# Two-layer decoder forward pass with cross-attention and split float32 matrix products

A Trainium2 kernel in raw Bass, and a series of changes to it. Each change is traced through the code, then its result is given.

Weights arrive in halves in `w_raw`; the scalar engine copies them into `w_hi`, and the vector engine, or GpSimd for some halves, puts the remainder in `w_lo`. The tensor engine forms each product of a projection from three matmuls (hi·hi, hi·lo, lo·hi): projections accumulate in banks 0 to 3 of `ps`, `down` in all eight, and the banks from `WORK` = 4 up take transposed activations, which become `act_hi` through `round_transposes` and `act_lo` through `rest_transposes`. The function `turn`, which the scalar and vector engines both have, closes an output projection: it scales and squares the last banks, updates `xres`, normalizes it for the next stage and evacuates that stage's transposes, row tile 0 before row tile 1. The engines are ordered against each other by counting semaphores such as `bank_free`, `work_full`, `hi_ev`, `y_scaled`, `x_done` and `w_used`, whose targets come from the counts in `plan` and `hi_ev_at` or, as for `y_scaled` and `x_done`, from running counters.

## The inputs

The reference program's inputs, by name, type and shape:

~~~text
x: float32 [1, 256, 2048]
mem: float32 [1, 256, 2048]
norms: float32 [2, 6, 2048]
mem_norm: float32 [2048]
even_w_in: float32 [1, 2048, 4096]
pool_w: float32 [1, 4, 256, 256]
pool_scale: float32 [1, 1024]
even_w_out: float32 [1, 2048, 2048]
odd_w_in: float32 [1, 2048, 6160]
gla_gate_w: float32 [1, 16, 1024]
gla_gate_b: float32 [1, 1024]
gla_gnorm: float32 [1, 512]
odd_w_out: float32 [1, 2048, 2048]
xattn_wq: float32 [2, 2048, 2048]
xattn_wk: float32 [2, 2048, 2048]
xattn_wv: float32 [2, 2048, 2048]
xattn_wo: float32 [2, 2048, 2048]
ffn_w_gate: float32 [2, 2048, 5632]
ffn_w_up: float32 [2, 2048, 5632]
ffn_w_down: float32 [2, 5632, 2048]
~~~

## The kernel

This version passes the check below. Parts that the changes do not touch are left out, as marked.

~~~python
from contextlib import ExitStack
import concourse.bass as bass
from concourse import mybir
F32 = mybir.dt.float32
F32R = mybir.dt.float32r
ALU = mybir.AluOpType
ACT = mybir.ActivationFunctionType
AX_X = mybir.AxisListType.X
P = 128
NB = 512
EPS = 1e-6
MASKED = -1e4
CHUNK = 2048
W_SLOTS = 4
HALF = CHUNK // 2
RAW_SLOTS = 4
WORK = 4
def build(nc, x, mem, norms, mem_norm, even_w_in, pool_w, pool_scale, even_w_out, odd_w_in, gate_w,
          gate_b, gnorm, odd_w_out, wq, wk, wv, wo, w_gate, w_up, w_down, out):
    T, D = x.shape
    MT = T // P
    KT = D // P
    FF = w_gate.shape[2]
    FT = FF // P
    LAYERS = norms.shape[0]
    SBH, SBD = 4, 256
    SBW = SBH * SBD
    GH, GK, GV, CH = 4, 256, 512, 64
    NCH = T // CH
    RANK = gate_w.shape[0]
    XH, XD = 4, D // 4
    assert (T, D, MT, KT, LAYERS) == (256, 2048, 2, 16, 2) and FF % NB == 0
    plan = {}
    at = {"a": 0, "c": 0, "u": 0, "r": 0, "rf": 0}
    def stage(name, quads=0, rounds=0, down=False):
        plan[name] = dict(at)
        at["a"] += quads + (1 if down else 0)
        at["c"] += 4 * quads + (FT if down else 0)
        at["u"] += quads // 2 + (1 if down else 0)
        at["r"] += rounds + (1 if down else 0)
        at["rf"] += rounds
# ... lines 42 to 76 left out
    CHUNKS = at["c"]
    NORMS = ["mem_norm"] + [f"{n}{l}" for l in range(LAYERS) for n in ("pre_mix", "pre_x", "pre_ff")]
    POSTS = [f"{n}{l}" for l in range(LAYERS) for n in ("mix_out", "x_out", "down")]
    def cut(w, s):
        return w.rearrange("(s k p) n -> s p k n", s=4, p=P)[s]
    with ExitStack() as ctx:
        cursor = [(nc.sbuf_base + 31) // 32 * 32]
        def place(name, shape, dt, offset):
            return nc.alloc_sbuf_tensor_at(name, [P] + shape, dt, offset=offset)
        def sb(name, shape, dt=F32):
            size = 4
            for n in shape:
                size *= n
            t = place(name, shape, dt, cursor[0])
            cursor[0] += (size + 31) // 32 * 32
            return t
        def sem(name):
            return ctx.enter_context(nc.semaphore(name))
        KB = 1024
# ... lines 96 to 159 left out
        ps = ctx.enter_context(nc.psum_tensor("ps", [P, 8, NB], F32))
        kv_dram = nc.dram_tensor("kv_scratch", (LAYERS, 2, P, KT * T), F32, kind="Internal").ap()
# ... lines 162 to 217 left out
        def stepper(eng, s):
            n = [0]
            def then(ins):
                n[0] += 1
                ins.then_inc(s, 1)
                eng.wait_ge(s, n[0])
            return then
        hi_ev_at, n_ev = {}, 0
        for name, banks in ([("mem_norm", 8), ("pre_mix0", 8), ("sb_pv", 4), ("pool_map", 8), ("pre_x0", 8),
                             ("x_pv0", 8), ("pre_ff0", 8), ("pre_mix1", 8), ("gla_t", 8), ("pre_x1", 8),
                             ("x_pv1", 8), ("pre_ff1", 8)]):
            hi_ev_at[name] = n_ev
            n_ev += banks
        block = ctx.enter_context(nc.Block())
        @block.sync
# ... lines 233 to 245 left out
            def pairs(name, w, n, col0=0):
                c0 = plan[name]["c"]
                with sp.Fori(0, n) as i:
                    for q in range(2):
                        for s in range(4):
                            src = cut(w, s)[:, :, bass.ds(i * (2 * NB) + (col0 + q * NB), NB)]
                            load(src, i * 8 + c0, 4 * q + s)
# ... lines 253 to 284 left out
            def load_gain(row):
                pool.dma_start(gain[:], row.partition_broadcast(P)).then_inc(gain_in, 16)
            def load_pre_gain(row):
                pool.dma_start(pre_gain[:], row.partition_broadcast(P)).then_inc(pre_gain_in, 16)
# ... lines 289 to 301 left out
            def roots(ms):
                for m in ms:
                    n_roots[0] += 1
                    pool.wait_ge(var_done, n_roots[0])
                    nc.gpsimd.tensor_tensor(rstd[:, m:m + 1], var[:, m:m + 1], half[:, 0:1], ALU.pow)\
                        .then_inc(rstd_done, 1)
            def turn_roots(c):
                for m in range(MT):
                    roots([m])
                    if m == 1:
                        lo_split(c, 2, (0,))
                    roots([m])
                    if m == 0:
                        lo_split(c, 1, (0, 1))
            def lo_split(c, s, halves):
                for h in halves:
                    part = slice(h * HALF, (h + 1) * HALF)
                    pool.wait_ge(hi_done, 2 * (c + s) + h + 1)
                    nc.gpsimd.tensor_tensor(w_lo[:, s, part], w_raw[:, (2 * s + h) % RAW_SLOTS, :],
                                            w_hi[:, s, part].bitcast(F32), ALU.subtract).then_inc(pool_lo, 1)
# ... lines 322 to 400 left out
        def _(act):
# ... lines 402 to 407 left out
            def split(c, s):
                act.wait_ge(w_used, c + (s + 1))
                for h in range(2):
                    slot = (2 * s + h) % RAW_SLOTS
                    act.wait_ge(raw_full[slot], c * 8 + (16 * ((2 * s + h) // RAW_SLOTS) + 16))
                    nc.scalar.activation(w_hi[:, s % W_SLOTS, h * HALF:(h + 1) * HALF], w_raw[:, slot, :],
                                         ACT.Copy).then_inc(hi_done, 1)
            def square_x(name, m, src=xres):
                nc.scalar.activation(y[:, m, :], src[:, m, :], ACT.Square, accum_out=ssq[:, m:m + 1])\
                    .then_inc(sq_done, 1)
            def round_transposes(name, m):
                pl = plan[name]
                for b in range(4):
                    act.wait_ge(work_full[WORK + b], pl["rf"] + m + 1)
                    nc.scalar.activation(
                        act_hi[:, 4 * b:4 * b + 4, m * P:(m + 1) * P],
                        ps[:, WORK + b, :].rearrange("p (k t) -> p k t", t=P), ACT.Copy).then_inc(hi_ev, 1)
            def pair(c, evac0, mid_pair, evac1, end_pair, after_first=None):
                split(c, 4)
                if after_first is not None:
                    after_first()
                split(c, 5)
                split(c, 6)
                evac0()
                split(c, 7)
                split(c, 8)
                mid_pair()
                split(c, 9)
                split(c, 10)
                evac1()
                end_pair()
                split(c, 11)
            nothing = lambda: None
            def take_m0(i, pl, q, dst, func=ACT.Copy, reuse=None):
                def run():
                    act.wait_ge(m0_done, i * 2 + (pl["a"] + q + 1))
                    if reuse is not None:
                        act.wait_ge(*reuse)
                    nc.scalar.activation(dst, ps[:, 2 * q, :], func).then_inc(bank_free[2 * q], 1)
                return run
            def transposed(name, dst, tile0=0):
                pl = plan[name]
                with act.Fori(0, 2) as i:
                    def take_t(q):
                        def run():
                            b = WORK + 2 * q
                            act.wait_ge(work_full[b], i + (pl["rf"] + 1))
                            nc.scalar.activation(dst[:, bass.ds(i * 8 + (tile0 + 4 * q), 2), :],
                                                 ps[:, b, :].rearrange("p (k t) -> p k t", t=T), ACT.Copy)\
                                .then_inc(bank_free[b], 1)
                        return run
                    def reuse(q):
                        return (work_full[WORK + 2 * q + 1], i + pl["rf"]) if pl["rf"] else None
                    pair(i * 8 + pl["c"],
                         take_m0(i, pl, 0, nat[:, 0, 0, :], reuse=reuse(0)), take_t(0),
                         take_m0(i, pl, 1, nat[:, 1, 0, :], reuse=reuse(1)), take_t(1))
            def natural(name, dst, pairs=None, mid=nothing, end=nothing):
                pl = plan[name]
                def one(i):
                    pair(i * 8 + pl["c"],
                         take_m0(i, pl, 0, dst[:, 0, bass.ds(i * (2 * NB), NB)]), mid,
                         take_m0(i, pl, 1, dst[:, 0, bass.ds(i * (2 * NB) + NB, NB)]), end)
                if pairs is None:
                    with act.Fori(0, 2) as i:
                        one(i)
                else:
                    for i in pairs:
                        one(i)
            banks_squared = [0]
            def square_banks(banks, m):
                for b, part in banks:
                    banks_squared[0] += 1
                    act.wait_ge(y_scaled, banks_squared[0])
                    bank = ps[:, b, :]
                    nc.scalar.activation(bank, bank, ACT.Square, accum_out=ssq_part[:, m, part:part + 1])\
                        .then_inc(bank_free[b], 1)
            xs_squared = [0]
            def turn(c, last, nxt):
                square_banks(last[0], 0)
                if c is not None:
                    split(c, 0)
                if nxt is not None:
                    act.wait_ge(x_done, xs_squared[0] + 1)
                    square_x(nxt, 0)
                    split(c, 1)
                in_work = last[1][0][0] >= WORK
                if nxt is not None and not in_work:
                    round_transposes(nxt, 0)
                square_banks(last[1], 1)
                if nxt is not None:
                    if in_work:
                        round_transposes(nxt, 0)
                    split(c, 2)
                    split(c, 3)
                    act.wait_ge(x_done, xs_squared[0] + 2)
                    square_x(nxt, 1)
                    round_transposes(nxt, 1)
                xs_squared[0] += 2
            def output(name, nxt):
                c = plan[name]["c"]
                pair(c, lambda: (square_banks([(0, 0)], 0), square_banks([(1, 0)], 1)), nothing,
                     lambda: (square_banks([(2, 1)], 0), square_banks([(3, 1)], 1)), nothing)
                for s in (12, 13, 14):
                    split(c, s)
                square_banks([(0, 2)], 0)
                square_banks([(1, 2)], 1)
                split(c, 15)
                turn(c + 16, ([(2, 3)], [(3, 3)]), nxt)
            def round_tiles(name, banks, first_tile, n_tiles, scale=None):
                pl = plan[name]
                for k, (b, rnd) in enumerate(banks):
                    act.wait_ge(work_full[b], pl["rf"] + rnd + 1)
                    if scale is None:
                        nc.scalar.activation(act_hi[:, first_tile + 2 * k:first_tile + 2 * k + 2, :],
                                             ps[:, b, :].rearrange("p (k t) -> p k t", t=T), ACT.Copy)\
                            .then_inc(hi_ev, 1)
                    else:
                        for j in range(2):
                            t = 2 * k + j
                            nc.scalar.activation(act_hi[:, first_tile + t, :], ps[:, b, j * T:(j + 1) * T],
                                                 ACT.Copy, scale=scale[:, t:t + 1]).then_inc(hi_ev, 1)
            act.wait_ge(mem_in[0], 16)
            square_x("mem_norm", 0, memx)
            split(0, 0)
            act.wait_ge(mem_in[1], 16)
            square_x("mem_norm", 1, memx)
            round_transposes("mem_norm", 0)
            split(0, 1)
            split(0, 2)
            split(0, 3)
            round_transposes("mem_norm", 1)
            act.wait_ge(x_in, 16)
            for m in range(MT):
                square_x("pre_mix0", m)
            for l in range(LAYERS):
                if l:
                    act.wait_ge(kv_out[2 * l - 2], 16)
                transposed(f"mk{l}", kx)
                pl = plan[f"mk{l}"]
                for b in range(WORK, 8):
                    act.wait_ge(bank_free[b], pl["r"] + 3)
                act.dma_start(kv_dram[l, 0], kx[:].rearrange("p k t -> p (k t)")).then_inc(kv_out[2 * l], 16)
                if l:
                    act.wait_ge(kv_out[2 * l - 1], 16)
                natural(f"mv{l}", vx)
                pl = plan[f"mv{l}"]
                for b in range(4):
                    act.wait_ge(bank_free[b], pl["u"] + 3)
                act.dma_start(kv_dram[l, 1], vx[:].rearrange("p m n -> p (m n)")).then_inc(kv_out[2 * l + 1], 16)
            for l in range(LAYERS):
                if l == 0:
                    for m in range(MT):
                        round_transposes("pre_mix0", m)
                    transposed("sb_qk", qk)
                    pl = plan["sb_z"]
                    for s_kv in kv_out:
                        act.wait_ge(s_kv, 16)
                    for h in range(SBH):
                        act.wait_ge(work_full[WORK + h], pl["rf"] + 1)
                        nc.scalar.activation(zs[:, h, :], ps[:, WORK + h, 0:384], ACT.Copy, scale=SBD ** -0.5)\
                            .then_inc(z_done, 1)
                        act.wait_ge(z_done, h + 1)
                        act.sem_inc(bank_free[WORK + h], 1)
                    act.wait_ge(z_masked, 2)
                    then(nc.scalar.activation(sp_t[:], zs[:], ACT.Abs))
                    then(nc.scalar.activation(sp_t[:], sp_t[:], ACT.Exp, scale=-1.0))
                    nc.scalar.activation(sp_t[:], sp_t[:], ACT.Ln, bias=1.0).then_inc(l_done, 1)
                    natural("sb_vu", vu, pairs=[0])
                    act.wait_ge(w_log, SBH)
# ... lines 577 to 587 left out
                else:
# ... lines 589 to 605 left out
                    def exp_state():
                        act.wait_ge(e_used, 1)
                        nc.scalar.activation(gla_e[:], gla_e[:], ACT.Exp, scale=s16).then_inc(e_done, 1)
                        nc.scalar.activation(dec[:], gb[:, :, :, CH - 1], ACT.Exp, scale=s16).then_inc(e_done, 1)
                    def exp_query():
                        act.wait_ge(e_used, 2)
                        nc.scalar.activation(gla_e[:], gb[:], ACT.Exp, scale=s16).then_inc(e_done, 1)
# ... lines 613 to 646 left out
                    for m in range(MT):
                        round_transposes("gla_t", m)
                output(f"mix_out{l}", f"pre_x{l}")
                transposed(f"xq{l}", qx)
# ... lines 651 to 666 left out
                round_tiles(f"x_pv{l}", [(WORK + k % 4, k // 4) for k in range(8)], 0, 16)
                output(f"x_out{l}", f"pre_ff{l}")
                pl = plan[f"gu{l}"]
                def silu(i):
                    def run():
                        for m in range(MT):
                            if m == 0:
                                act.wait_ge(m0_done, i * 2 + (pl["a"] + 1))
                            else:
                                act.wait_ge(w_used, i * 8 + (pl["c"] + 4 + W_SLOTS))
                            act.wait_ge(bank_free[2 + m], i + (pl["u"] + 1))
                            nc.scalar.activation(nat[:, 1, m, :], ps[:, m, :], ACT.Silu)\
                                .then_inc(bank_free[m], 1)
                    return run
                def take_mid(i, k=0):
                    def run():
                        for b in (4, 6):
                            act.wait_ge(work_full[b], i + (pl["rf"] + 1 - k))
                            nc.scalar.activation(mid[:, bass.ds(i * 4 + (b - WORK - 4 * k), 1), :],
                                                 ps[:, b:b + 1, 0:T], ACT.Copy).then_inc(bank_free[b], 1)
                    return run
                pair(pl["c"], silu(0), nothing, nothing, nothing)
                with act.Fori(1, FF // NB) as i:
                    pair(i * 8 + pl["c"], silu(i), nothing, nothing, nothing, take_mid(i, 1))
                take_mid(FF // NB - 1)()
                pu, pl = pl, plan[f"down{l}"]
                jit0 = l * FT
                for b in range(WORK, 8):
                    act.wait_ge(bank_free[b], pl["r"] + 1)
                def jit(i, s):
                    act.wait_ge(w_used, i * 4 + (pl["c"] + s - 4 + 1 + W_SLOTS))
                    nc.scalar.activation(act_hi[:, s % 4:s % 4 + 1, :], mid[:, bass.ds(i * 4 + s, 1), :],
                                         ACT.Copy).then_inc(jit_hi, 1)
                act.wait_ge(w_used, pl["c"] + W_SLOTS)
                for s in range(4):
                    nc.scalar.activation(act_hi[:, s, :], mid[:, s, :], ACT.Copy).then_inc(jit_hi, 1)
                with act.Fori(0, FT // 4 - 1) as i:
                    for s in range(4):
                        jit(i, s + 4)
                        split(i * 4 + pl["c"], s + 4)
                more = l < LAYERS - 1
                turn(pl["c"] + FT if more else None, [[(4 * m + n, n) for n in range(4)] for m in range(MT)],
                     f"pre_mix{l + 1}" if more else None)
        @block.vector
        def _(dve):
            then = stepper(dve, dve_step)
            def split(c, s, halves=(0, 1)):
                for h in halves:
                    part = slice(h * HALF, (h + 1) * HALF)
                    dve.wait_ge(hi_done, c * 2 + (2 * s + h + 1))
                    nc.vector.tensor_tensor(w_lo[:, s % W_SLOTS, part], w_raw[:, (2 * s + h) % RAW_SLOTS, :],
                                            w_hi[:, s % W_SLOTS, part].bitcast(F32), ALU.subtract)\
                        .then_inc(lo_done, 1)
            pool_halves = [0]
            def pool_split(n):
                pool_halves[0] += n
                dve.wait_ge(pool_lo, pool_halves[0])
                dve.sem_inc(lo_done, n)
            n_roots = [0]
            def root(m):
                nc.vector.tensor_scalar(var[:, m:m + 1], ssq[:, m:m + 1], 1.0 / D, EPS, ALU.mult, ALU.add)\
                    .then_inc(var_done, 1)
                n_roots[0] += 1
            def root_ready():
                dve.wait_ge(rstd_done, n_roots[0])
            gains = [0, 0]
            def gain_ready(kind=0):
                gains[kind] += 1
                dve.wait_ge((gain_in, pre_gain_in)[kind], 16 * gains[kind])
            def normed(m, src, g):
                nc.vector.scalar_tensor_tensor(out=y[:, m, :], in0=src[:, m, :], scalar=rstd[:, m:m + 1],
                                               in1=g[:], op0=ALU.mult, op1=ALU.mult).then_inc(h_done, 1)
            n_sq = [0]
            def x_root(m):
                n_sq[0] += 1
                dve.wait_ge(sq_done, n_sq[0])
                root(m)
            def rest_transposes(name, m, banks=range(4)):
                e0 = hi_ev_at[name]
                for b in banks:
                    dve.wait_ge(hi_ev, e0 + 4 * m + b + 1)
                    sl = (slice(None), slice(4 * b, 4 * b + 4), slice(m * P, (m + 1) * P))
                    nc.vector.tensor_tensor(act_lo[sl], ps[:, WORK + b, :].rearrange("p (k t) -> p k t", t=P),
                                            act_hi[sl].bitcast(F32), ALU.subtract)\
                        .then_inc(bank_free[WORK + b], 1)
            def pair(c, evac0, mid_pair, evac1, end_pair, after_first=None):
                split(c, 4)
                if after_first is not None:
                    after_first()
                split(c, 5)
                split(c, 6)
                evac0()
                split(c, 7)
                split(c, 8)
                mid_pair()
                split(c, 9)
                split(c, 10)
                evac1()
                end_pair()
                split(c, 11)
            nothing = lambda: None
            def take_m1(i, pl, q, dst, reuse=None):
                def run():
                    dve.wait_ge(w_used, i * 8 + (pl["c"] + 4 * q + 4 + W_SLOTS))
                    if reuse is not None:
                        dve.wait_ge(*reuse)
                    nc.vector.tensor_copy(dst, ps[:, 2 * q + 1, :]).then_inc(bank_free[2 * q + 1], 1)
                return run
            def transposed(name, dst):
                pl = plan[name]
                with dve.Fori(0, 2) as i:
                    def take_t(q):
                        def run():
                            b = WORK + 2 * q + 1
                            dve.wait_ge(work_full[b], i + (pl["rf"] + 1))
                            nc.vector.tensor_copy(dst[:, bass.ds(i * 8 + (4 * q + 2), 2), :],
                                                  ps[:, b, :].rearrange("p (k t) -> p k t", t=T))\
                                .then_inc(bank_free[b], 1)
                        return run
                    def reuse(q):
                        return (work_full[WORK + 2 * q + 1], i + pl["rf"]) if pl["rf"] else None
                    pair(i * 8 + pl["c"],
                         take_m1(i, pl, 0, nat[:, 0, 1, :], reuse(0)), take_t(0),
                         take_m1(i, pl, 1, nat[:, 1, 1, :], reuse(1)), take_t(1))
            def natural(name, dst, pairs=None, mid=nothing, end=nothing):
                pl = plan[name]
                def one(i):
                    pair(i * 8 + pl["c"],
                         take_m1(i, pl, 0, dst[:, 1, bass.ds(i * (2 * NB), NB)]), mid,
                         take_m1(i, pl, 1, dst[:, 1, bass.ds(i * (2 * NB) + NB, NB)]), end)
                if pairs is None:
                    with dve.Fori(0, 2) as i:
                        one(i)
                else:
                    for i in pairs:
                        one(i)
            def scale_bank(b, m, col):
                cols = slice(col, col + NB)
                nc.vector.tensor_tensor(y[:, m, cols], ps[:, b, :], gain[:, cols], ALU.mult).then_inc(y_scaled, 1)
            def x_update(m):
                nc.vector.scalar_tensor_tensor(out=xres[:, m, :], in0=y[:, m, :], scalar=rstd[:, m:m + 1],
                                               in1=xres[:, m, :], op0=ALU.mult, op1=ALU.add).then_inc(x_done, 1)
            def turn(c, last, ready, freed, nxt):
                def output_root(m, between=lambda: None):
                    dve.wait_ge(*ready[m])
                    for b, col in last[m]:
                        scale_bank(b, m, col)
                    between()
                    for f in freed[m]:
                        dve.wait_ge(*f)
                    then(nc.vector.tensor_reduce(ssq[:, m:m + 1], ssq_part[:, m, :], AX_X, ALU.add))
                    root(m)
                output_root(0)
                root_ready()
                x_update(0)
                if nxt is not None:
                    split(c, 0)
                    x_root(0)
                    root_ready()
                    gain_ready(1)
                    normed(0, xres, pre_gain)
                    pool_split(2)
                early = 2 if nxt is not None and last[1][0][0] < WORK else 0
                output_root(1, (lambda: rest_transposes(nxt, 0, range(early))) if early else (lambda: None))
                if nxt is not None:
                    rest_transposes(nxt, 0, range(early, 4))
                root_ready()
                x_update(1)
                if nxt is not None:
                    pool_split(1)
                    split(c, 2, (1,))
                    split(c, 3, (0,))
                    x_root(1)
                    split(c, 3, (1,))
                    root_ready()
                    normed(1, xres, pre_gain)
                    rest_transposes(nxt, 1)
            def output(name, nxt):
                pl = plan[name]
                c = pl["c"]
                gain_ready()
                def scale(i, q):
                    def run():
                        for m in range(MT):
                            if m == 0:
                                dve.wait_ge(m0_done, pl["a"] + 2 * i + q + 1)
                            else:
                                dve.wait_ge(w_used, c + 8 * i + 4 * q + 4 + W_SLOTS)
                            scale_bank(2 * q + m, m, (2 * i + q) * NB)
                    return run
                pair(c, scale(0, 0), nothing, scale(0, 1), nothing)
                for s in (12, 13, 14):
                    split(c, s)
                scale(1, 0)()
                split(c, 15)
                turn(c + 16, [[(2, 3 * NB)], [(3, 3 * NB)]],
                     [(m0_done, pl["a"] + 4), (w_used, c + 16 + W_SLOTS)],
                     [[(bank_free[m], pl["u"] + 3), (bank_free[2 + m], pl["u"] + 3)] for m in range(MT)], nxt)
            def rest_tiles(name, banks, first_tile, scale=None):
                e0 = hi_ev_at[name]
                for k, b in enumerate(banks):
                    if scale is None:
                        dve.wait_ge(hi_ev, e0 + k + 1)
                        sl = slice(first_tile + 2 * k, first_tile + 2 * k + 2)
                        nc.vector.tensor_tensor(act_lo[:, sl, :], ps[:, b, :].rearrange("p (k t) -> p k t", t=T),
                                                act_hi[:, sl, :].bitcast(F32), ALU.subtract)\
                            .then_inc(bank_free[b], 1)
                    else:
                        for j in range(2):
                            t = 2 * k + j
                            dve.wait_ge(hi_ev, e0 + 2 * k + 2)
                            ins = nc.vector.scalar_tensor_tensor(
                                out=act_lo[:, first_tile + t, :], in0=ps[:, b, j * T:(j + 1) * T],
                                scalar=scale[:, t:t + 1], in1=act_hi[:, first_tile + t, :].bitcast(F32),
                                op0=ALU.mult, op1=ALU.subtract)
                        ins.then_inc(bank_free[b], 1)
            gain_ready(1)
            x_root(0)
            root_ready()
            normed(0, memx, pre_gain)
            split(0, 0)
            rest_transposes("mem_norm", 0)
            x_root(1)
            split(0, 1)
            root_ready()
            normed(1, memx, pre_gain)
            split(0, 2)
            split(0, 3)
            rest_transposes("mem_norm", 1)
            gain_ready()
            for m in range(MT):
                x_root(m)
                root_ready()
                normed(m, xres, gain)
            for l in range(LAYERS):
                if l:
                    dve.wait_ge(kv_out[2 * l - 2], 16)
                transposed(f"mk{l}", kx)
                if l:
                    dve.wait_ge(kv_out[2 * l - 1], 16)
                natural(f"mv{l}", vx)
            dve.wait_ge(work_full[4], plan["vec"]["rf"] + 1)
            nc.vector.tensor_copy(vec[:], ps[:, 4, 0:16]).then_inc(vec_done, 1)
            dve.wait_ge(vec_done, 1)
            dve.sem_inc(bank_free[4], 1)
            for l in range(LAYERS):
                if l == 0:
                    for m in range(MT):
                        rest_transposes("pre_mix0", m)
                    transposed("sb_qk", qk)
                    dve.wait_ge(l_done, 1)
# ... lines 918 to 941 left out
                else:
# ... lines 943 to 970 left out
                    def fours(tns):
                        return tns[:].rearrange("p k c t -> p (k c) t")
                    bc = lambda col: fours(gb)[:, :, col:col + 1].broadcast_to([P, 8 * NCH, CH])
                    nc.vector.tensor_tensor(fours(gla_e), fours(gb), bc(CH // 2), ALU.subtract)\
                        .then_inc(gate_done, 1)
                    qt = qk[:, 0:8, :].rearrange("p k t -> p (k t)")
                    kt_ = qk[:, 8:16, :].rearrange("p k t -> p (k t)")
                    flat = lambda tns: tns[:].rearrange("p k c t -> p (k c t)")
                    def state_gates():
                        dve.wait_ge(e_done, 1)
                        nc.vector.tensor_tensor(fours(gla_e), bc(CH - 1), fours(gb), ALU.subtract)\
                            .then_inc(e_used, 1)
                    def chunk_forms():
                        nc.vector.scalar_tensor_tensor(out=flat(qi), in0=flat(qi), scalar=GK ** -0.5, in1=qt,
                                                       op0=ALU.mult, op1=ALU.mult)
                        nc.vector.tensor_tensor(flat(ki), flat(ki), kt_, ALU.mult)
                        dve.wait_ge(e_done, 3)
                        nc.vector.tensor_tensor(kt_, kt_, flat(gla_e), ALU.mult).then_inc(e_used, 1)
                    def state_queries():
                        dve.wait_ge(e_done, 4)
                        then(nc.vector.scalar_tensor_tensor(out=qt, in0=flat(gla_e), scalar=GK ** -0.5, in1=qt,
                                                            op0=ALU.mult, op1=ALU.mult))
# ... lines 993 to 1024 left out
                    def times_gate(cols, quads):
                        def run():
                            dve.wait_ge(gnorm_used, 1)
                            for b, n in quads:
                                dve.wait_ge(bank_free[b], plan["gla_r"]["u"] + 1 + n)
                            for m in range(MT):
                                nc.vector.tensor_tensor(y[:, m, cols], y[:, m, cols], gr[:, m, cols], ALU.mult)\
                                    .then_inc(o_done, 1)
                        return run
# ... lines 1034 to 1036 left out
                    for m in range(MT):
                        rest_transposes("gla_t", m)
                output(f"mix_out{l}", f"pre_x{l}")
                transposed(f"xq{l}", qx)
# ... lines 1041 to 1076 left out
                def take_mid(i, k=0):
                    def run():
                        for b in (5, 7):
                            dve.wait_ge(work_full[b], i + (pl["rf"] + 1 - k))
                            nc.vector.tensor_copy(mid[:, bass.ds(i * 4 + (b - WORK - 4 * k), 1), :],
                                                  ps[:, b:b + 1, 0:T]).then_inc(bank_free[b], 1)
                    return run
# ... lines 1084 to 1089 left out
                def jit(i, s):
                    dve.wait_ge(jit_hi, i * 4 + (jit0 + s + 1))
                    nc.vector.tensor_tensor(act_lo[:, s % 4:s % 4 + 1, :], mid[:, bass.ds(i * 4 + s, 1), :],
                                            act_hi[:, s % 4:s % 4 + 1, :].bitcast(F32), ALU.subtract)\
                        .then_inc(jit_done, 1)
# ... lines 1095 to 1111 left out
        def _(pe):
# ... lines 1113 to 1115 left out
            def mm(dst, lhs, rhs, start=True, stop=True, loose=False):
                return nc.tensor.matmul(dst, lhs, rhs, start=start, stop=stop, skip_group_check=loose)
            def skip(b, pl, k=0):
                pe.wait_ge(bank_free[b], pl["r"] + k + 1)
                pe.sem_inc(bank_free[b], 1)
                pe.sem_inc(work_full[b], 1)
            def emptied(b, pl, k=0):
                pe.wait_ge(bank_free[b], pl["r"] + k + 1)
            def mms(kt, m, s, k, dst):
                tok, wcols = slice(m * P, (m + 1) * P), slice(k * NB, (k + 1) * NB)
                mm(dst, act_hi[:, kt, tok], w_hi[:, s, wcols], kt == 0, False)
                mm(dst, act_hi[:, kt, tok], w_lo[:, s, wcols], False, False)
                return mm(dst, act_lo[:, kt, tok], w_hi[:, s, wcols], False, kt == KT - 1)
            def quad_by_tile(c, use, q, ready=None, transpose_m=None):
                if transpose_m is not None:
                    transpose_m(0)
                for m in range(MT):
                    pe.wait_ge(bank_free[2 * q + m], use)
                    for s in range(4):
                        if m == 0:
                            pe.wait_ge(lo_done, c * 2 + (2 * (4 * q + s + 1) + RAW_SLOTS))
                            if s == 3 and transpose_m is not None:
                                transpose_m(1)
                        if ready is not None:
                            ready(s, m)
                        for k in range(4):
                            last = mms(4 * s + k, m, s, k, ps[:, 2 * q + m, :])
                        if m == MT - 1:
                            last.then_inc(w_used, 1)
                        elif s == 3:
                            last.then_inc(m0_done, 1)
            def quad(c, use, q, after_first=None):
                for m in range(MT):
                    pe.wait_ge(bank_free[2 * q + m], use)
                for s in range(4):
                    pe.wait_ge(lo_done, c * 2 + (2 * (4 * q + s + 1) + RAW_SLOTS))
                    if s == 1 and after_first is not None:
                        after_first()
                    order = [(k, m) for k in range(4) for m in range(MT)] if s < 3 else \
                        [(k, m) for m in range(MT) for k in range(4)]
                    for k, m in order:
                        last = mms(4 * s + k, m, s, k, ps[:, 2 * q + m, :])
                        if s == 3 and k == 3 and m == 0:
                            last.then_inc(m0_done, 1)
                    last.then_inc(w_used, 1)
            def transpose_quad(i, pl, q):
                use = i + pl["u"] + 2
# ... lines 1163 to 1173 left out
            def transposes(name, ready_sem, n0):
                pl = plan[name]
                def run(m):
                    pe.wait_ge(ready_sem, n0 + m + 1)
                    for b in range(4):
                        emptied(WORK + b, pl, m)
                        for k in range(4):
                            ins = nc.tensor.transpose(ps[:, WORK + b, k * P:(k + 1) * P],
                                                      y[:, m, (4 * b + k) * P:(4 * b + k + 1) * P], ident[:])
                        ins.then_inc(work_full[WORK + b], 1)
                return run
            def opening(name, source, ready_sem, n0):
                pl, src = plan[name], plan[source]
                def ready(s, m):
                    pe.wait_ge(bank_free[WORK + s], src["r"] + m + 2)
                quad_by_tile(pl["c"], pl["u"] + 1, 0, ready, transposes(source, ready_sem, n0))
            def transposed(name, source=None):
                pl = plan[name]
                def second(i):
                    quad(i * 8 + pl["c"], i + (pl["u"] + 1), 1, lambda: transpose_quad(i, pl, 0))
                    transpose_quad(i, pl, 1)
                if source is None:
                    with pe.Fori(0, 2) as i:
                        quad(i * 8 + pl["c"], i + (pl["u"] + 1), 0)
# ... lines 1198 to 1203 left out
            def natural(name, pairs=None):
                pl = plan[name]
                def one(i):
                    for q in range(2):
                        quad(i * 8 + pl["c"], i + (pl["u"] + 1), q)
                if pairs is None:
                    with pe.Fori(0, 2) as i:
                        one(i)
# ... lines 1212 to 1214 left out
            def output(name, opened=False):
                pl = plan[name]
                if not opened:
                    quad(pl["c"], pl["u"] + 1, 0)
                quad(pl["c"], pl["u"] + 1, 1)
                quad(pl["c"] + 8, pl["u"] + 2, 0)
                quad_by_tile(pl["c"] + 8, pl["u"] + 2, 1)
            def act_ready(name, rounds):
                pe.wait_ge(bank_free[7], plan[name]["r"] + rounds + 1)
# ... lines 1224 to 1232 left out
            for l in range(LAYERS):
# ... lines 1234 to 1407 left out
                with pe.Fori(1, FF // NB) as i:
                    quad(i * 8 + pl["c"], i + (pl["u"] + 1), 0, lambda: transpose_mid(i, 1))
                    quad(i * 8 + pl["c"], i + (pl["u"] + 1), 1)
                transpose_mid(FF // NB - 1)
                pl = plan[f"down{l}"]
                jit0 = l * FT
                def row_ready(i, s):
                    pe.wait_ge(lo_done, i * 8 + (2 * (pl["c"] + s + 1) + RAW_SLOTS))
                    pe.wait_ge(jit_done, i * 4 + (jit0 + s + 1))
                def row(s, m, start=False):
                    tok = slice(m * P, (m + 1) * P)
                    for a, w, st in ((act_hi, w_hi, start), (act_hi, w_lo, False), (act_lo, w_hi, False)):
                        for n in range(4):
                            ins = mm(ps[:, 4 * m + n, :], a[:, s, tok], w[:, s, n * NB:(n + 1) * NB],
                                     st, True, True)
                    return ins
# ... lines 1424 to 1427 left out
                for s in range(4):
                    row_ready(0, s)
                    for m in range(MT):
                        last = row(s, m, s == 0)
                    last.then_inc(w_used, 1)
                with pe.Fori(1, FT // 4 - 1) as i:
                    for s in range(4):
                        row_ready(i, s)
                        for m in range(MT):
                            last = row(s, m)
                        last.then_inc(w_used, 1)
                for m in range(MT):
                    for s in range(4):
                        if m == 0:
                            row_ready(FT // 4 - 1, s)
                        last = row(s, m)
                        if m == MT - 1:
                            last.then_inc(w_used, 1)
                        elif s == 3:
                            last.then_inc(m0_done, 1)
_INS = ["x", "mem", "norms", "mem_norm", "even_w_in", "pool_w", "pool_scale", "even_w_out", "odd_w_in",
        "gla_gate_w", "gla_gate_b", "gla_gnorm", "odd_w_out", "xattn_wq", "xattn_wk", "xattn_wv", "xattn_wo",
        "ffn_w_gate", "ffn_w_up", "ffn_w_down"]
_FIRST_ONLY = {"x", "mem", "even_w_in", "pool_w", "pool_scale", "even_w_out", "odd_w_in", "gla_gate_w",
               "gla_gate_b", "gla_gnorm", "odd_w_out"}
def kernel(**inputs):
# ... lines 1454 to 1458 left out
    for name in _INS:
        a = np.ascontiguousarray(inputs[name])
        arrays[f"in_{name}"] = a
        ap = nc.dram_tensor(f"in_{name}", a.shape, mybir.dt.from_np(a.dtype), kind="ExternalInput").ap()
        args.append(ap[0] if name in _FIRST_ONLY else ap)
    shape = inputs["x"].shape
    out = nc.dram_tensor("out", shape, F32, kind="ExternalOutput").ap()
# ... lines 1466 to 1469 left out
~~~

## The check

Each version is built for the chip and then run in the instruction-level simulator with its race detector on. The run must end, and the outputs must be finite and agree with the reference within bounds. A version can fail by a data race (a PSUM bank conflict among them), a semaphore race, a deadlock, NaN or inf, wrong values, a read of memory that it has not written, or a refusal by the build. The simulator fills memory that was never written with NaN and refuses most reads of bytes that still belong to an earlier tile.

## Change 1, to the kernel above

~~~diff
--- before.py
+++ after.py
@@ -811,7 +811,6 @@
                     dve.wait_ge(*ready[m])
                     for b, col in last[m]:
                         scale_bank(b, m, col)
-                    between()
                     for f in freed[m]:
                         dve.wait_ge(*f)
                     then(nc.vector.tensor_reduce(ssq[:, m:m + 1], ssq_part[:, m, :], AX_X, ALU.add))
~~~

The call of `between()` is dropped from `output_root`, which still takes the argument but no longer runs it. Two things are to be checked: whether `rest_transposes` still writes `act_lo` for all four `WORK` banks of row tile 0 in every turn with a `nxt`, and whether `bank_free[4]` and `bank_free[5]` still reach the counts that the tensor engine waits for.

In `output` the vector engine passes `[[(2, 3 * NB)], [(3, 3 * NB)]]` as `last`, so `last[1][0][0]` is 3, below `WORK`, and `early` is 2. Banks 4 and 5 of row tile 0 were left to the lambda handed over as `between`; the call after `output_root(1)` takes `range(early, 4)`, banks 6 and 7 only. With the lambda never called, `act_lo[:, 0:8, 0:128]` keeps its old contents.

The first such turn is that of `mix_out0`. Let r be `plan["pre_x0"]["r"]`. `run(0)` writes a bank at `bank_free` r + 1, and the row tile 0 evacuation brings r + 2. Banks 6 and 7 get there; banks 4 and 5 stay at r + 1.

In `opening`, `ready(0, 0)` waits for `bank_free[4]` at r + 2. The next increment of that semaphore belongs to `rest_transposes(nxt, 1)`, which waits for `hi_ev` at e0 + 5. That comes from `round_transposes(nxt, 1)`, which needs `work_full[4]` at `pl["rf"]` + 2. Only `run(1)` raises it, and `run(1)` stands behind the blocked wait and needs r + 2 itself. The circle is closed.

Verdict: it deadlocks.

Result: the version deadlocked.

~~~text
DeadlockException: Deadlock detected!
simulate(): machine quiescent with 37 timeline(s) still parked — deadlock:
  core 0 I-10799: parked on DeviceAcquire { device: Engine { engine: PE, component: WAIT_STAGE }, role: OTHER, parts: DeviceParts { mask: 65535, mode: 0 } }
  core 0 I-10799: parked on SemWait { wait: SyncWait { sync_type: semaphore, id: 114, ant_name: Some("bank_free4"), wait_mode: sem_ge_imm, wait_value: Some(18), wait_reg: None }, receive_overhead_ns: 29 }
  core 0 I-10800: parked on DeviceAcquire { device: Engine { engine: PE, component: WAIT_STAGE }, role: OTHER, parts: DeviceParts { mask: 65535, mode: 0 } }
  core 0 I-10801: parked on DeviceAcquire { device: Engine { engine: PE, component: WAIT_STAGE }, role: OTHER, parts: DeviceParts { mask: 65535, mode: 0 } }
[cut]
~~~

## Change 2, to the kernel above

~~~diff
--- before.py
+++ after.py
@@ -490,13 +490,9 @@
                     act.wait_ge(x_done, xs_squared[0] + 1)
                     square_x(nxt, 0)
                     split(c, 1)
-                in_work = last[1][0][0] >= WORK
-                if nxt is not None and not in_work:
-                    round_transposes(nxt, 0)
                 square_banks(last[1], 1)
                 if nxt is not None:
-                    if in_work:
-                        round_transposes(nxt, 0)
+                    round_transposes(nxt, 0)
                     split(c, 2)
                     split(c, 3)
                     act.wait_ge(x_done, xs_squared[0] + 2)
@@ -741,9 +737,9 @@
                 n_sq[0] += 1
                 dve.wait_ge(sq_done, n_sq[0])
                 root(m)
-            def rest_transposes(name, m, banks=range(4)):
+            def rest_transposes(name, m):
                 e0 = hi_ev_at[name]
-                for b in banks:
+                for b in range(4):
                     dve.wait_ge(hi_ev, e0 + 4 * m + b + 1)
                     sl = (slice(None), slice(4 * b, 4 * b + 4), slice(m * P, (m + 1) * P))
                     nc.vector.tensor_tensor(act_lo[sl], ps[:, WORK + b, :].rearrange("p (k t) -> p k t", t=P),
@@ -807,11 +803,10 @@
                 nc.vector.scalar_tensor_tensor(out=xres[:, m, :], in0=y[:, m, :], scalar=rstd[:, m:m + 1],
                                                in1=xres[:, m, :], op0=ALU.mult, op1=ALU.add).then_inc(x_done, 1)
             def turn(c, last, ready, freed, nxt):
-                def output_root(m, between=lambda: None):
+                def output_root(m):
                     dve.wait_ge(*ready[m])
                     for b, col in last[m]:
                         scale_bank(b, m, col)
-                    between()
                     for f in freed[m]:
                         dve.wait_ge(*f)
                     then(nc.vector.tensor_reduce(ssq[:, m:m + 1], ssq_part[:, m, :], AX_X, ALU.add))
@@ -826,10 +821,9 @@
                     gain_ready(1)
                     normed(0, xres, pre_gain)
                     pool_split(2)
-                early = 2 if nxt is not None and last[1][0][0] < WORK else 0
-                output_root(1, (lambda: rest_transposes(nxt, 0, range(early))) if early else (lambda: None))
+                output_root(1)
                 if nxt is not None:
-                    rest_transposes(nxt, 0, range(early, 4))
+                    rest_transposes(nxt, 0)
                 root_ready()
                 x_update(1)
                 if nxt is not None:
~~~

Both engines now handle row tile 0's transposes in `turn` only after row tile 1's output: `round_transposes` follows `square_banks(last[1], 1)`, and `rest_transposes` takes all four banks after `output_root(1)`. Two things are to be checked: whether `square_banks` and `output_root(1)` wait for nothing that comes after them, and whether `hi_ev` and `bank_free` still receive every increment their waiters count.

`square_banks(last[1], 1)` waits only for `y_scaled`. An output projection has eight scaled banks, and the eighth count comes from `scale_bank` on bank 3, at the head of `output_root(1)`. Ahead of it stands `ready[1]`, `(w_used, c + 16 + W_SLOTS)`, raised by the last matmul of `quad_by_tile(pl["c"] + 8, pl["u"] + 2, 1)`. The `freed` waits on `bank_free[1]` and `bank_free[3]` are met by the squares. Scaling, squaring and reducing therefore need no rounding and no `rest_transposes`. After `down`, `in_work` already put the squares first, and these free banks 4 to 7 for the transposes.

`round_transposes` still adds 4 to `hi_ev` per row tile, 8 per stage as in the table behind `hi_ev_at`. `rest_transposes(nxt, 0)` waits for e0 + 1 to e0 + 4, all raised before the scalar engine's next wait on the vector engine, `x_done` for row tile 1. Its loop over `range(4)` adds one `bank_free` per `WORK` bank, which gives the r + 2 that `ready(s, 0)` and `emptied` with k = 1 count. The rounding's `work_full` counts come from `run(0)`, whose source `y[:, 0, :]` is written by `normed(0, xres, pre_gain)` before `output_root(1)`, so each wait has its producer ahead of it.

Verdict: it passes the check.

Result: the version passed the check.

## Change 3, to the kernel above

~~~diff
--- before.py
+++ after.py
@@ -826,10 +826,9 @@
                     gain_ready(1)
                     normed(0, xres, pre_gain)
                     pool_split(2)
-                early = 2 if nxt is not None and last[1][0][0] < WORK else 0
-                output_root(1, (lambda: rest_transposes(nxt, 0, range(early))) if early else (lambda: None))
+                output_root(1)
                 if nxt is not None:
-                    rest_transposes(nxt, 0, range(early, 4))
+                    rest_transposes(nxt, 0)
                 root_ready()
                 x_update(1)
                 if nxt is not None:
~~~

The vector engine now runs all of `rest_transposes(nxt, 0)` after `output_root(1)`, while the scalar engine keeps its order in `turn`. Two things are to be checked: whether `rest_transposes` still covers each bank once, keeping the `bank_free` counts, and whether `round_transposes(nxt, 0)`, which can precede `square_banks(last[1], 1)`, completes without any `bank_free` increment from the delayed `rest_transposes`.

`rest_transposes` has the default `banks=range(4)`, so the one call after `output_root(1)` waits for `hi_ev` at e0 + 1 to e0 + 4 and adds one to each of `bank_free[4]` to `bank_free[7]`. Before, the same four increments came as two plus two after `output`, and in one call after `down`, where `early` was 0. `between` now takes its default `lambda: None`. Each bank still reaches r + 2, with r the stage's `pl["r"]`.

After `output`, `last[1]` is bank 3, so the scalar engine rounds first, waiting for `work_full[4]` to `work_full[7]` at `pl["rf"]` + 1. `run(0)` raises each once, writing four different banks; `emptied` asks for r + 1, a count that earlier stages supply. Its source `y[:, 0, :]` is written by `normed(0, xres, pre_gain)`, which precedes `output_root(1)`. The tensor engine may then stop in `ready(0, 0)` at r + 2, but the `w_used` count that `output_root(1)` needs belongs to matmuls issued earlier.

So the scalar engine rounds, then squares bank 3 after its `y_scaled`. That meets the `freed` waits, the reduce runs, and `rest_transposes` finds its four `hi_ev` counts and releases the tensor engine.

Verdict: it passes the check.

Result: the version passed the check.

## Change 4, on top of change 2

~~~diff
--- before.py
+++ after.py
@@ -490,9 +490,13 @@
                     act.wait_ge(x_done, xs_squared[0] + 1)
                     square_x(nxt, 0)
                     split(c, 1)
+                in_work = last[1][0][0] >= WORK
+                if nxt is not None and not in_work:
+                    round_transposes(nxt, 0)
                 square_banks(last[1], 1)
                 if nxt is not None:
-                    round_transposes(nxt, 0)
+                    if in_work:
+                        round_transposes(nxt, 0)
                     split(c, 2)
                     split(c, 3)
                     act.wait_ge(x_done, xs_squared[0] + 2)
~~~

On the scalar engine, `round_transposes(nxt, 0)` moves back ahead of `square_banks(last[1], 1)` when the last banks lie below `WORK`; the vector engine still runs `rest_transposes` after `output_root(1)`. Two things are to be checked: whether the four `work_full` waits can be met before `output_root(1)` finishes, and whether each path through `turn` with a `nxt` calls `round_transposes(nxt, 0)` exactly once.

The early rounding waits for `work_full[WORK + b]` at `pl["rf"]` + 1, one count for each of four banks. `run(0)` supplies all four: it asks `emptied` for `bank_free` at `pl["r"]` + 1, which no evacuation of this stage has to raise, and reads `y[:, 0, :]`, which `normed(0, xres, pre_gain)` writes before `output_root(1)` begins. The wait inside `output_root(1)`, `(w_used, c + 16 + W_SLOTS)`, concerns matmuls that the tensor engine issues ahead of `run(0)`, and the TensorE page of the Trainium skill states that matmuls complete in program order. The scalar engine thus gets past rounding, squares bank 3 once `scale_bank` has raised `y_scaled`, and so meets `freed`. `rest_transposes(nxt, 0)` follows and finds `hi_ev` at e0 + 4.

With a `nxt`, `in_work` is false after `output`, where `last[1][0][0]` is 3, and the first call runs. It is true after `down`, where the value is 4, and the second call runs once `square_banks` has freed banks 4 to 7. The two conditions exclude each other and cover both cases, so `hi_ev` gains 4 for row tile 0 in every such turn.

Verdict: it passes the check.

Result: the version passed the check.

## Change 5, to the kernel above

~~~diff
--- before.py
+++ after.py
@@ -490,13 +490,9 @@
                     act.wait_ge(x_done, xs_squared[0] + 1)
                     square_x(nxt, 0)
                     split(c, 1)
-                in_work = last[1][0][0] >= WORK
-                if nxt is not None and not in_work:
-                    round_transposes(nxt, 0)
                 square_banks(last[1], 1)
                 if nxt is not None:
-                    if in_work:
-                        round_transposes(nxt, 0)
+                    round_transposes(nxt, 0)
                     split(c, 2)
                     split(c, 3)
                     act.wait_ge(x_done, xs_squared[0] + 2)
~~~

The scalar engine now always runs `square_banks(last[1], 1)` before `round_transposes(nxt, 0)`, while the vector engine keeps its early `rest_transposes` inside `output_root(1)`. Two things are to be checked: whether every `y_scaled` count that `square_banks` needs is raised before the vector engine waits on `hi_ev` in `between()`, and whether the `freed` waits still order the `tensor_reduce` after the writes of `ssq_part`.

In `output_root(1)` the vector engine waits for `ready[1]`, issues `scale_bank` for every entry of `last[1]`, and only then calls `between()`. An output projection scales banks 0, 1, 2, 3, 0, 1, 2, 3, and the scalar engine squares them in that order, so its wait in `square_banks(last[1], 1)` is met by the eighth `scale_bank`, issued before the vector engine can stop on `hi_ev`. The squares wait for nothing else. `round_transposes(nxt, 0)` follows, fed by `run(0)`, which needs `y[:, 0, :]` from the earlier `normed(0, xres, pre_gain)` and `bank_free` at `pl["r"]` + 1. It raises `hi_ev` by 4, and `between()` needs two of them. After `down`, `in_work` gave this scalar order already.

After `output`, `freed[1]` holds `bank_free[1]` and `bank_free[3]` at `pl["u"]` + 3. Bank 1 carries parts 0 and 2 of `ssq_part[:, 1, :]`, bank 3 parts 1 and 3, and the second square of each bank brings this count. The increment sits on the instruction with the `accum_out`; by the PSUM page of the Trainium skill it fires on completion. The `tensor_reduce` thus reads four finished parts.

Verdict: it passes the check.

Result: the version passed the check.

## Change 6, on top of change 5

~~~diff
--- before.py
+++ after.py
@@ -490,9 +490,11 @@
                     act.wait_ge(x_done, xs_squared[0] + 1)
                     square_x(nxt, 0)
                     split(c, 1)
+                in_work = last[1][0][0] >= WORK
+                if nxt is not None and not in_work:
+                    round_transposes(nxt, 0)
                 square_banks(last[1], 1)
                 if nxt is not None:
-                    round_transposes(nxt, 0)
                     split(c, 2)
                     split(c, 3)
                     act.wait_ge(x_done, xs_squared[0] + 2)
~~~

The scalar engine's `round_transposes(nxt, 0)` moves ahead of `square_banks(last[1], 1)` under the condition `not in_work`, and the call after `square_banks` is removed. Two things are to be checked: whether the early rounding can finish before row tile 1's banks are squared, and whether `hi_ev` reaches the counts in `rest_transposes` in the turn after `down`, where `last[1]` starts at bank 4.

In a turn after `output`, `last[1]` is bank 3 and `in_work` is false. The rounding waits for `work_full` counts from `run(0)`, which needs `y[:, 0, :]` from the earlier `normed(0, xres, pre_gain)` and `bank_free` at `pl["r"]` + 1. Nothing there depends on squaring bank 3, so this place holds.

After `down0`, `last[1]` is banks 4 to 7, `in_work` is true, and no line now calls `round_transposes("pre_mix1", 0)`. The entries ahead of `pre_mix1` add up to e0 = 52, and `hi_ev` stays there. The vector engine stops in `rest_transposes(nxt, 0, ...)` on bank 4, waiting for 53. `x_update(1)` lies behind it. The scalar engine goes on to `act.wait_ge(x_done, xs_squared[0] + 2)`, which only `x_update(1)` meets; its next `hi_ev` increments, in `round_transposes(nxt, 1)`, come after that wait. The two engines hold each other.

The tensor engine joins them. The square of bank 4 leaves `bank_free[4]` at r + 1, with r = `plan["pre_mix1"]["r"]`, and `run(0)` adds nothing to it. `ready(0, 0)`, and `run(1)` through `emptied`, ask for r + 2, which only the blocked evacuation would add.

Verdict: it deadlocks.

Result: the version deadlocked.

~~~text
DeadlockException: Deadlock detected!
simulate(): machine quiescent with 41 timeline(s) still parked — deadlock:
  core 0 I-12693: parked on DeviceAcquire { device: Engine { engine: PE, component: WAIT_STAGE }, role: OTHER, parts: DeviceParts { mask: 65535, mode: 0 } }
  core 0 I-12693: parked on SemWait { wait: SyncWait { sync_type: semaphore, id: 114, ant_name: Some("bank_free4"), wait_mode: sem_ge_imm, wait_value: Some(40), wait_reg: None }, receive_overhead_ns: 29 }
  core 0 I-12694: parked on DeviceAcquire { device: Engine { engine: PE, component: WAIT_STAGE }, role: OTHER, parts: DeviceParts { mask: 65535, mode: 0 } }
  core 0 I-12695: parked on DeviceAcquire { device: Engine { engine: PE, component: WAIT_STAGE }, role: OTHER, parts: DeviceParts { mask: 65535, mode: 0 } }
[cut]
~~~
